# A change to a kernel

A Trainium2 kernel in Tile. Each change is traced through the code before it is run; then its result is given, and at the end why.

## The inputs

From the reference program:

~~~python
D_MODEL = 2048
BATCH = 1
SEQ = 256
DEPTH = 1
EPS = 1e-6
NEG = -1e30
Q_BLOCK = 128
MLA_HEADS = 8
MLA_Q_LORA = 512
MLA_KV_LORA = 256
MLA_NOPE = 128
MLA_ROPE = 64
MLA_V = 128
ROPE_THETA = 10000.0
NSA_HEADS = 16
NSA_GROUPS = 2
NSA_HPG = NSA_HEADS // NSA_GROUPS
NSA_DK = 64
CMP_LEN = 32
CMP_STRIDE = 16
CMP_HIDDEN = 128
SLC_LEN = 64
SLC_TOPK = 16
WINDOW = 512
FORCE_SCORE = 1e4
MIX_WIDTH = MLA_HEADS * MLA_V + NSA_HEADS * NSA_DK
IN_SIZES = (MLA_Q_LORA, MLA_KV_LORA, MLA_ROPE, NSA_HEADS * NSA_DK) + (NSA_GROUPS * NSA_DK,) * 6 + (3 * NSA_HEADS,)
IN_COLS = sum(IN_SIZES)
D_FF = -(-8 * D_MODEL // (3 * 256)) * 256
kernel_name = 'hybrid_mla_nsa_parallel_heads'
_drawn_inputs = setup_inputs
def setup_inputs(seed: int = 0) -> dict:
    key = jax.random.key(seed)
    ks = jax.random.split(key, 24)
    f32 = jnp.float32
    def nrm(k, shape, fan_in):
        return jax.random.normal(k, shape, f32) * (fan_in ** -0.5)
    def gain(k, shape):
        return 1.0 + 0.01 * jax.random.normal(k, shape, f32)
    L = DEPTH
    return {
        'x': jax.random.normal(ks[0], (BATCH, SEQ, D_MODEL), f32),
        'attn_norm_g': gain(ks[1], (L, D_MODEL)),
        'w_in': nrm(ks[2], (L, D_MODEL, IN_COLS), D_MODEL),
        'mla_q_norm_g': gain(ks[3], (L, MLA_Q_LORA)),
        'mla_kv_norm_g': gain(ks[4], (L, MLA_KV_LORA)),
        'w_uq': nrm(ks[5], (L, MLA_Q_LORA, MLA_HEADS * (MLA_NOPE + MLA_ROPE)), MLA_Q_LORA),
        'w_uk': nrm(ks[6], (L, MLA_KV_LORA, MLA_HEADS * MLA_NOPE), MLA_KV_LORA),
        'w_uv': nrm(ks[7], (L, MLA_KV_LORA, MLA_HEADS * MLA_V), MLA_KV_LORA),
        'cmp_pos_k': 0.1 * jax.random.normal(ks[8], (L, CMP_LEN, NSA_DK), f32),
        'cmp_pos_v': 0.1 * jax.random.normal(ks[9], (L, CMP_LEN, NSA_DK), f32),
        'w_cmp_k1': nrm(ks[10], (L, CMP_LEN * NSA_DK, CMP_HIDDEN), CMP_LEN * NSA_DK),
        'w_cmp_k2': nrm(ks[11], (L, CMP_HIDDEN, NSA_DK), CMP_HIDDEN),
        'w_cmp_v1': nrm(ks[12], (L, CMP_LEN * NSA_DK, CMP_HIDDEN), CMP_LEN * NSA_DK),
        'w_cmp_v2': nrm(ks[13], (L, CMP_HIDDEN, NSA_DK), CMP_HIDDEN),
        'w_o': nrm(ks[14], (L, MIX_WIDTH, D_MODEL), MIX_WIDTH),
        'ffn_norm_g': gain(ks[15], (L, D_MODEL)),
        'w_gate': nrm(ks[16], (L, D_MODEL, D_FF), D_MODEL),
        'w_up': nrm(ks[17], (L, D_MODEL, D_FF), D_MODEL),
        'w_down': nrm(ks[18], (L, D_FF, D_MODEL), D_FF),
        'final_norm_g': gain(ks[19], (D_MODEL,)),
    }
def setup_inputs(seed=0):
    import zlib
    import numpy as np
    out = dict(_drawn_inputs(seed))
    spreads = {}
    factors = {'attn_norm_g': 8.0,
     'mla_q_norm_g': 8.0,
     'mla_kv_norm_g': 8.0,
     'cmp_pos_k': 8.0,
     'ffn_norm_g': 30.265,
     'final_norm_g': 33.868,
     'cmp_pos_v': 8.0}
    for name, (base, spread) in spreads.items():
        noise = np.random.default_rng([zlib.crc32(name.encode()), seed]).standard_normal(out[name].shape)
        drawn = base * np.exp(spread * noise) if base else spread * noise
        out[name] = jnp.asarray(drawn.astype(out[name].dtype))
    for name, factor in factors.items():
        out[name] = (out[name] * factor).astype(out[name].dtype)
    return out
~~~

## The kernel

This version passes the check below. Parts that the changes do not touch are left out, as marked.

~~~python
from contextlib import ExitStack
import numpy as np
import concourse.bass as bass
import concourse.tile as tile
from concourse import mybir
from concourse._compat import with_exitstack
F32 = mybir.dt.float32
F32R = mybir.dt.float32r
BF16 = mybir.dt.bfloat16
AF = mybir.ActivationFunctionType
ALU = mybir.AluOpType
AX = mybir.AxisListType
P = 128
S = 256
D = 2048
KD = D // P
FF = 5632
NF = FF // P
NFH = NF // 2
EPS = 1e-6
NEG = -1e30
C_Q, C_KV, C_KR, C_NQ = 0, 512, 768, 832
C_KC, C_VC, C_KS, C_VS, C_KW, C_VW, C_G = 1856, 1984, 2112, 2240, 2368, 2496, 2624
G1W = 880
# ... lines 25 to 30 stand in the diff
        return [("w", k) for k in keys]
    def A(name, i):
        return [(name, i, 0), (name, i, 1)]
    s += [("rb0",)] + w(("q", 0, 0)) + [("gates",)] + w(("q", 0, 1), ("w1k", 0), ("q", 1, 0))
    s += [("rope_k",)] + w(("w1k", 1), ("q", 1, 1), ("w1v", 0), ("cq", 0, 0))
    s += [("ck",)] + w(("w1v", 1), ("cq", 0, 1))
    extra = [A("cq", 1), A("cq", 2), A("cq", 3), A("ckv", 0), A("ckv", 1), [("uk", 0)],
             [("uk", 1), ("uv", 0), ("uv", 1)], [("uq", 0), ("uq", 1), ("uq", 2)],
             [("woN", 0, 0), ("uq", 3), ("woN", 0, 1)]]
    after = {(0, 3): [("cv",)], (3, 0): [("ssq", "q")], (3, 3): [("rb", "q")],
             (5, 0): [("ssq", "kv")], (5, 1): [("rb", "kv")], (8, 0): [("rope", 0)], (8, 1): [("rope", 1)]}
    late = []
    for p in range(9):
        d = (A("q", p + 2) if p + 2 < 8 else []) + extra[p]
        if p < 8:
            s += [("qk", p, 0)]
        for i, k in enumerate(d):
# ... lines 48 to 58 left out
            s += after.get((p, i), [])
    s += [("mqk", 0)]
    extra = [[("woN", 0, 2), ("woN", 0, 3)]]
    for dg in range(1, 4):
        extra += [([("uq", 3 + dg)] if dg < 3 else []) + [("woN", dg, 0), ("woN", dg, 1)],
                  [("woN", dg, 2), ("woN", dg, 3)]]
    for m in range(1, 8):
        d = extra[m - 1]
        s += w(d[0]) + (late if m == 1 else []) + [("mqk", m), ("mt", m - 1)] + w(*d[1:]) + [("mpv", m - 1)]
    s += w(("woM", 0, 0)) + [("mt", 7)] + w(("woM", 0, 1)) + [("mpv", 7)] + w(("woM", 0, 2), ("woM", 0, 3))
    for dg in range(1, 4):
        s += w(("woM", dg, 0), ("woM", dg, 1)) + [("tp", dg - 1)] + w(("woM", dg, 2), ("woM", dg, 3))
    for h in range(2):
        for f in range(h * NFH, (h + 1) * NFH):
            if f == 0:
                s += w(("gate", 0, 0), ("up", 0, 0)) + [("tp", 3)] + w(("gate", 1, 0), ("up", 1, 0))
# ... lines 75 to 122 stand in the diff
                    nc.vector.tensor_sub(lo[:, c0:c2], raw[:, c0:c2], hi[:, c0:c2].bitcast(F32))
                    if c2 < c1:
# ... lines 125 to 135 stand in the diff
def layer_kernel(ctx: ExitStack, tc: tile.TileContext, a: dict, out: bass.AP):
    nc = tc.nc
    order = plan()
    i_w = [i for i, k in enumerate(order) if k[0] != "g1"][0]
    def wsrc(i):
# ... lines 141 to 147 stand in the diff
    cst1 = cp.tile([P, 544], F32, name="cst1")
    ident, maskf, w2 = cst1[:, 0:128], cst1[:, 128:256], cst1[:, 256:384]
    VM = cst1[:, 384:448].rearrange("p (t h c) -> p t h c", t=2, h=2)
    VV = cst1[:, 448:512].rearrange("p (t h c) -> p t h c", t=2, h=2)
    posk, posv = cst1[:, 512:528], cst1[:, 528:544]
    cst2 = cp.tile([P, 640], F32, name="cst2")
    perm, cosT, sinT = cst2[:, 0:128], cst2[:, 128:384], cst2[:, 384:640]
    dummy = cp.tile([P, 2], F32, name="dummy")
    half = cp.tile([P, 2], F32, name="half")
    ones = cp.tile([P, 1], F32, name="ones")
    x = cp.tile([P, 2, D], F32, name="x")
    RB = cp.tile([P, S], F32, name="RB")
    RBq = cp.tile([P, S], F32, name="RBq")
    RBkv = cp.tile([P, S], F32, name="RBkv")
# ... lines 162 to 168 stand in the diff
    nc.scalar.activation(dummy, half, AF.Exp)
    def rms_rstd(dst, ss, n):
        nc.vector.tensor_scalar(dst, ss, 1.0 / n, EPS, op0=ALU.mult, op1=ALU.add)
        nc.gpsimd.tensor_tensor(dst, dst, half, op=ALU.pow)
    def bcast_rows(dst, col, ps):
        for t in range(2):
            nc.tensor.transpose(ps[:, t * P:(t + 1) * P], col[:, t:t + 1].to_broadcast([P, P]), ident)
        nc.scalar.copy(dst, ps[:, 0:S])
    def mmA(ps, hi, lo, act, start, stop):
        nc.tensor.matmul(ps[0:hi.shape[1], :], hi, act, start=start, stop=False)
        nc.tensor.matmul(ps[0:hi.shape[1], 0:S], lo, act[:, 0, :], start=False, stop=stop)
    def mm3(ps, hi, lo, act, start, stop):
        nc.tensor.matmul(ps, hi, act[:, 0, :], start=start, stop=False)
        nc.tensor.matmul(ps, hi, act[:, 1, :], start=False, stop=False)
        nc.tensor.matmul(ps, lo, act[:, 0, :], start=False, stop=stop)
    ps = ctx.enter_context(tc.tile_pool(name="ps", bufs=1, space=bass.MemoryType.PSUM))
    def bank(tag, name):
        return ps.tile([P, 512], F32, tag=tag, name=name, bufs=2 if tag in ("ds", "PT") else 1)
    def bank2(name):
        return ps.tile([P, 2, 512], F32, tag="S1", name=name)
    ctx.enter_context(tc.manual_schedule(engines={mybir.EngineType.PE}))
    steps = iter(program())
# ... lines 191 to 196 stand in the diff
    def evac(pt, rb, name, rows=P, tag="u"):
        u = ap.tile([P, S], F32, tag=tag, name=f"u_{name}", bufs=2 if tag == "u" else 1)
        nc.vector.tensor_mul(u[:rows], pt[:rows, 0:S], rb[:rows])
        return u
    def evac2(pt, rb, name):
        u = ap.tile([P, 2, S], F32, tag="scr", name=f"u_{name}", bufs=3)
        nc.vector.tensor_mul(u, pt.rearrange("p (a c) -> p a c", a=2), rb[:, None, :].to_broadcast([P, 2, S]))
        return u
    hT = hp.tile([P, KD, 2, S], F32R, tag="big", name="hT")
    KS = [ap.tile([P, KSW], F32R, name=f"KS{g}") for g in range(2)]
    KA = [ap.tile([P, KSW], F32R, name=f"KA{g}") for g in range(2)]
    ps_k = [bank("ds", "ps_kc"), bank("ds", "ps_vc"), bank("S0", "ps_krg")]
    s1 = bank2("ps_kskw")
    ps_k += [s1[:, 0, :], s1[:, 1, :]]
    ps_v = [bank("PT", "ps_v0"), bank("PT", "ps_v1")]
    cols = [(0, 128), (128, 256), (256, 368), (368, 496), (496, 624)]
    def after(dst):
        nc.gpsimd.tensor_copy(dst, lo[:, 0:1].bitcast(F32))
    xcs = {}
    for k in range(KD):
        if k in (0, 1, 6, 10):
            c0 = (k + 3) // 4 * 4 if k < 6 else k + 2
            t = xcs[c0] = ap.tile([P, 4, S], F32, tag="xt", name=f"xt{c0}", bufs=2)
            if k == 0:
                nc.sync.dma_start(t[:, 0:1, :], a["xT"][:, 0:1, :])
                W._dma(1)
                nc.sync.dma_start(t[:, 1:4, :], a["xT"][:, 1:4, :])
            else:
                after(t[:, 0, 0:1])
                nc.sync.dma_start(t, a["xT"][:, c0:c0 + 4, :])
        xc = xcs[k - k % 4]
        if k == 3:
            after(cst1[:, 0:1])
            nc.sync.dma_start(cst1, a["c1"])
        if k in (5, 7, 9, 11):
            i = (k - 5) // 2
            t, xs = i // 2, slice(i % 2 * 1024, i % 2 * 1024 + 1024)
            after(x[:, t, xs.start:xs.start + 1])
            nc.sync.dma_start(x[:, t, xs], a["x"][:, t, xs])
        if k == 13:
            after(cst2[:, 0:1])
            nc.sync.dma_start(cst2, a["c2"])
        if k == 14:
            nc.vector.tensor_copy(identb, ident)
            nc.vector.tensor_copy(maskb, maskf[:, None, :].to_broadcast([P, 2, P]))
            for g in range(2):
                nc.gpsimd.dma_start(KA[g][64:70, :], a["augk"])
            for t in range(2):
                for i in range(4):
                    square_sum(t, i)
            nc.vector.tensor_reduce(ssq[:, 1, :, 0], ssq[:, 0, :, :], axis=AX.X, op=ALU.add)
            rms_rstd(rstd[:, 0, :], ssq[:, 1, :, 0], D)
        nc.scalar.activation(hT[:, k, 0, :], xc[:, k % 4, :], AF.Copy, scale=gcols[:, k:k + 1])
# ... lines 250 to 256 stand in the diff
        for t in range(2):
            h_, l_ = hT[:, k, 0, t * P:(t + 1) * P], hT[:, k, 1, t * P:(t + 1) * P]
            nc.tensor.matmul(ps_v[t][:, 0:S], h_, hi[:, 624:880], start=st, stop=False)
            nc.tensor.matmul(ps_v[t][:, 0:S], h_, lo[:, 624:880], start=False, stop=False)
            nc.tensor.matmul(ps_v[t][:, 0:S], l_, hi[:, 624:880], start=False, stop=sp)
    assert next(steps) == ("rb0",)
    bcast_rows(RB, rstd[:, 0, :], bank("O", "ps_rb"))
    kc = evac(ps_k[0], RB, "kc")
    vc = evac(ps_k[1], RB, "vc")
    krg = evac(ps_k[2], RB, "krg", rows=112, tag="krg")
    def blocks_of(src, pos, name):
        t = ap.tile([P, 768], F32, tag="e", name=f"bl_{name}", bufs=4)
        bl = t[:, 0:512].rearrange("p (j g c) -> p j g c", j=16, g=2)
        k2 = t[:, 512:768].rearrange("p (g m) -> p g m", g=2)
        nc.gpsimd.memset(t[:, 0:512], 0.0)
        for g in range(2):
            for l in range(2):
                nc.scalar.copy(k2[64 * l:64 * l + 64, g, :], src[64 * g:64 * g + 64, l:S:2])
        for g in range(2):
            for j in (0, 8):
                nc.gpsimd.tensor_tensor(bl[:, j:j + 8, g, 0:15],
                                        k2[:, g, j:j + 120].rearrange("p (c l) -> p l c", l=8),
                                        pos[:, j:j + 8, None].to_broadcast([P, 8, 15]), op=ALU.add)
        return bl
    def put_keys(u, off, name):
        khi = ap.tile([P, S], F32R, tag="scr", name=f"kh_{name}", bufs=3)
        nc.scalar.copy(khi, u)
        kv = [t.rearrange("p (a c) -> p a c", a=2)[:, :, off:off + P] for t in KS]
        ka = [t.rearrange("p (a c) -> p a c", a=2)[:, :, off:off + P] for t in KA]
        for g in range(2):
            r = slice(64 * g, 64 * g + 64)
# ... lines 288 to 290 left out
            nc.scalar.copy(kv[g][64:128], hv)
# ... lines 292 to 296 left out
    for t in range(2):
        vf = ap.tile([P, S], F32, tag="u", name=f"vf{t}", bufs=2)
        nc.vector.tensor_scalar(vf, ps_v[t][:, 0:S], rstd[:, 0, t:t + 1], None, op0=ALU.mult)
        vf4 = vf.rearrange("p (b c) -> p b c", b=4)
        nc.scalar.copy(V[:, t, :, 0, :], vf4)
        nc.vector.tensor_sub(V[:, t, :, 1, :], vf4, V[:, t, :, 0, :].bitcast(F32))
    def do_gates():
        gp = bank("S0", "ps_g")
        for t in range(2):
            nc.tensor.transpose(gp[:, t * P:t * P + 112], krg[0:112, t * P:(t + 1) * P], ident[0:112, 0:112])
        nc.scalar.activation(gates, gp[:, 0:S].rearrange("p (t c) -> p t c", t=2)[:, :, 64:112], AF.Exp, scale=-1.0)
        nc.vector.tensor_scalar(gates, gates, 1.0, None, op0=ALU.add)
# ... lines 309 to 316 left out
    st = {}
    def compress_hidden(which, j, w):
        if j == 0:
            st["h" + which] = bank("PT" if which == "k" else "O", f"ps_h{which}")
# ... lines 321 to 323 left out
        if j == 1:
# ... lines 325 to 327 left out
            nc.scalar.activation(e, hid, AF.Exp, scale=-1.0)
            nc.vector.tensor_scalar(e, e, 1.0, None, op0=ALU.add)
# ... lines 330 to 332 left out
    def compress_keys():
        o = st["hk"][:, 256:512]
        nc.tensor.matmul(o[0:64, 0:32], w2[:, 0:64], st["hsk"], start=True, stop=True)
        for g in range(2):
            src = o[0:64, 16 * g:16 * g + 16]
            nc.scalar.copy(KS[g][0:64, 256:272], src)
            nc.scalar.copy(KS[g][64:128, 256:272], src)
            nc.vector.tensor_sub(KA[g][0:64, 256:272], src, KS[g][0:64, 256:272].bitcast(F32))
    def compress_values():
# ... lines 342 to 345 left out
        for g in range(2):
            src = o[0:16, 64 * g:64 * g + 64]
            for r in (0, 64):
                nc.scalar.copy(VCS[g][r:r + 16, 0, :], src)
            nc.vector.tensor_sub(VCS[g][32:48, 0, :], src, VCS[g][0:16, 0, :].bitcast(F32))
    def nsa_q(p, pt):
# ... lines 352 to 354 left out
        u = evac(pt, RB, f"q{p}")
        nc.scalar.copy(qs[0:64, 0, :], u[0:64])
        nc.scalar.copy(qs[64:128, 1, :], u[64:128])
# ... lines 358 to 360 left out
        nc.scalar.copy(qa[0:64, 1, :], qs[64:128, 1, :].bitcast(F32))
        st["q", p] = qs, qa
    def nsa_scores(p, hh):
# ... lines 364 to 368 left out
        s0 = bank("S0", f"s0_{h}")
        s1 = bank2(f"s1_{h}")
        q0, q1 = slice(0, P), slice(P, S)
# ... lines 372 to 374 left out
        nc.tensor.matmul(s1[:, 0, 0:272], qs[:, hh, q1], KS[g][:, 0:272], start=True, stop=False)
        nc.tensor.matmul(s1[:, 0, 0:272], qa[0:70, hh, q1], KA[g][0:70, 0:272], start=False, stop=True)
        nc.tensor.matmul(s1[:, 1, 0:256], qs[:, hh, q1], KS[g][:, 272:528], start=True, stop=False)
        nc.tensor.matmul(s1[:, 1, 0:256], qa[0:70, hh, q1], KA[g][0:70, 272:528], start=False, stop=False)
        nc.tensor.matmul(s1[:, 1, 0:256], identb, maskb, start=False, stop=True)
# ... lines 380 to 382 left out
        v1 = s1[:, :, 0:256].rearrange("p b (r k) -> p r b k", r=2)
        nc.vector.tensor_reduce(nm[:, 0, :], v0, axis=AX.X, op=ALU.max)
        nc.vector.tensor_reduce(nm[:, 1, :], v1, axis=AX.XY, op=ALU.max)
        nc.vector.tensor_scalar(nm, nm, -NSA_SCALE, None, op0=ALU.mult)
        nc.vector.tensor_add(sc[:, 0, hh, :], s0[:, 256:272], VM[:, 0, 0, :])
        nc.vector.tensor_add(sc[:, 1, hh, :], s1[:, 0, 256:272], VM[:, 1, 0, :])
        e = ap.tile([P, 768], F32, tag="e", name=f"e{h}", bufs=4)
        for r in range(2):
            nc.scalar.activation(e[:, r * P:(r + 1) * P], v0[:, r, :], AF.Exp, bias=nm[:, 0, r:r + 1],
                                 scale=NSA_SCALE, accum_out=ls[:, 0, r:r + 1])
        for r in range(2):
            ev = e[:, S + r * S:S + (r + 1) * S].rearrange("p (b k) -> p b k", b=2)
            nc.scalar.activation(ev, v1[:, r, :, :], AF.Exp, bias=nm[:, 1, r:r + 1],
                                 scale=NSA_SCALE, accum_out=ls[:, 1, r:r + 1])
        nc.vector.reciprocal(ls, ls)
        nc.vector.tensor_mul(ls, ls, gates[:, :, 3 * h + 1:3 * h + 3])
        for r in range(2):
            w = e[:, r * P:(r + 1) * P]
            nc.scalar.activation(w, w, AF.Copy, scale=ls[:, 0, r:r + 1])
            w = e[:, S + r * S:S + (r + 1) * S]
            nc.vector.tensor_scalar(w, w, ls[:, 1, r:r + 1], None, op0=ALU.mult)
        st["e", p, hh] = e
        if hh == 1:
            mc = ap.tile([P, 2, 2], F32, tag="mc", name=f"mc{p}", bufs=2)
            lc = ap.tile([P, 2, 2], F32, tag="lc", name=f"lc{p}", bufs=2)
            nc.vector.tensor_reduce(mc, sc, axis=AX.X, op=ALU.max)
            nc.vector.tensor_tensor(sc, sc, mc[:, :, :, None].to_broadcast([P, 2, 2, 16]), op=ALU.subtract)
            nc.scalar.activation(sc, sc, AF.Exp, scale=NSA_SCALE)
            nc.vector.tensor_reduce(lc, sc, axis=AX.X, op=ALU.add)
            nc.vector.reciprocal(lc, lc)
            nc.vector.tensor_mul(lc, lc, gates[:, :, 6 * p:6 * p + 6:3])
            nc.vector.tensor_tensor(sc, sc, lc[:, :, :, None].to_broadcast([P, 2, 2, 16]), op=ALU.mult)
            q = PCE[p % 2]
            nc.scalar.copy(q[:, :, :, 0:16], sc)
# ... lines 417 to 419 left out
    def nsa_transpose(p, r):
        ph = ap.tile([P, 2, 384], F32R, tag="ph", name=f"ph{p}_{r}", bufs=2)
        pl = ap.tile([P, 2, 384], F32R, tag="pl", name=f"pl{p}_{r}", bufs=2)
        for hh in range(2):
            pt = bank("PT", f"pt{p}_{r}_{hh}")
            e = st["e", p, hh]
            for i, c in enumerate((r * P, S + r * S, S + r * S + P)):
                nc.tensor.transpose(pt[:, i * P:(i + 1) * P], e[:, c:c + P], ident)
            nc.scalar.copy(ph[:, hh, :], pt[:, 0:384])
            nc.vector.tensor_sub(pl[:, hh, :], pt[:, 0:384], ph[:, hh, :].bitcast(F32))
        st["pt", p, r] = ph, pl
    def nsa_pv(p, r):
        g = p // 4
        if r == 0:
            st["o"] = ps.tile([P, 2, S], F32, tag="O", name=f"o{p}")
        o = st["o"]
        ph, pl = st["pt", p, r]
        for c in range(2):
            v = V[:, c, 2 * r + g].rearrange("p a d -> p (a d)")
            cs = slice(0, S) if c == 0 else slice(S, 384)
# ... lines 440 to 442 left out
    def cmp_transpose(p):
        sc = PCE[p % 2].bitcast(F32)
        pc = bank("O", f"pc{p}")
# ... lines 446 to 448 left out
        nc.scalar.copy(PCT, pc[0:80, :])
    def cmp_pv(p):
# ... lines 451 to 454 left out
        nc.scalar.copy(u[0:64], o[64:128, 0, :])
        nc.scalar.copy(u[64:128], o[0:64, 1, :])
        for hh in range(2):
            rr = slice(64 * hh, 64 * hh + 64)
            nc.vector.tensor_add(u[rr], o[rr, hh, :], u[rr])
        split(oT[:, 8 + p, 0, :], oT[:, 8 + p, 1, :], u)
# ... lines 461 to 465 left out
    QR = oT[:, 4:8]
    def split(dh, dl, u, eng=nc.vector):
        nc.scalar.copy(dh, u)
        eng.tensor_sub(dl, u, dh.bitcast(F32))
    def latent(pt, dst, i, gi, name):
        u = evac(pt, RB, name)
        g = gcols[:, gi:gi + 1]
        if i == 0:
            nc.scalar.activation(sqs[:, 0, :], u, AF.Square)
        else:
            nc.scalar.activation(sqs[:, 1, :], u, AF.Square)
            nc.gpsimd.tensor_add(sqs[:, 0, :], sqs[:, 0, :], sqs[:, 1, :])
        nc.scalar.activation(dst[:, i, 0, :], u, AF.Copy, scale=g)
        nc.vector.scalar_tensor_tensor(dst[:, i, 1, :], u, g, dst[:, i, 0, :].bitcast(F32),
                                       op0=ALU.mult, op1=ALU.subtract)
    def latent_sum(name):
        which, n = (1, 512) if name == "q" else (2, 256)
        sp = bank("ds", f"ps_ss{name}")
        for t in range(2):
            nc.tensor.matmul(sp[:, t:t + 1], sqs[:, 0, t * P:(t + 1) * P], ones, start=True, stop=True)
        rms_rstd(rstd[:, which, :], sp[:, 0:2], n)
    def latent_rows(name):
        which, rb = (1, RBq) if name == "q" else (2, RBkv)
        bcast_rows(rb, rstd[:, which, :], bank("ds", f"ps_rb{name}"))
    def rope_key():
        rp = bank("S0", "ps_ropek")
# ... lines 492 to 496 left out
        split(KRH[0:64], KRL[0:64], t[0:64])
        nc.scalar.copy(KRH[64:128], KRH[0:64].bitcast(F32))
        nc.vector.tensor_copy(KRL[64:128], KRL[0:64].bitcast(F32))
    def rope_queries(j):
        u = st["qr", j]
        if j == 0:
            st["rope"] = bank2("ps_ropeq")
# ... lines 504 to 511 left out
        nc.scalar.copy(q[0:64, :, 0, :], u[0:64])
        nc.scalar.copy(q[64:128, :, 1, :], u[64:128])
        nc.vector.tensor_sub(q[64:128, :, 0, :], u[0:64], q[0:64, :, 0, :].bitcast(F32))
        nc.vector.tensor_sub(q[0:64, :, 1, :], u[64:128], q[64:128, :, 1, :].bitcast(F32))
    def mla_scores(m):
        hh, qn, qr = m % 2, st["qn", m], QR[:, m // 2]
        sb = bank("S0", f"ms_{m}")
        hr = slice(64 * hh, 64 * hh + 64)
        for t, sv in ((0, sb[:, 0:P]), (1, sb[:, P:384])):
            q_ = slice(t * P, (t + 1) * P)
# ... lines 522 to 530 left out
        nc.vector.tensor_reduce(nm[:, 0, 0:1], sb[:, 0:P], axis=AX.X, op=ALU.max)
        nc.vector.tensor_reduce(nm[:, 0, 1:2], sb[:, P:384], axis=AX.X, op=ALU.max)
        nc.vector.tensor_scalar(nm[:, 0, :], nm[:, 0, :], -MLA_SCALE, None, op0=ALU.mult)
        e = ap.tile([P, 768], F32, tag="e", name=f"me{m}", bufs=4)
        for t, c in ((0, slice(0, P)), (1, slice(P, 384))):
            nc.scalar.activation(e[:, c], sb[:, c], AF.Exp, bias=nm[:, 0, t:t + 1], scale=MLA_SCALE,
                                 accum_out=ls[:, 0, t:t + 1])
        nc.vector.reciprocal(ls[:, 0, :], ls[:, 0, :])
        for t, c in ((0, slice(0, P)), (1, slice(P, 384))):
            nc.vector.tensor_scalar(e[:, c], e[:, c], ls[:, 0, t:t + 1], None, op0=ALU.mult)
        st["me", m] = e
    def mla_transpose(m):
        e = st["me", m]
        pt = bank("PT", f"mpt{m}")
        for i in range(3):
            nc.tensor.transpose(pt[:, i * P:(i + 1) * P], e[:, i * P:(i + 1) * P], ident)
        ph = ap.tile([P, 2, 384], F32R, tag="ph", name=f"mph{m}", bufs=2)
        pl = ap.tile([P, 2, 384], F32R, tag="pl", name=f"mpl{m}", bufs=2)
        split(ph[:, 0, :], pl[:, 0, :], pt[:, 0:384])
        st["mp", m] = ph, pl
    def mla_pv(m):
        ph, pl = st["mp", m]
        o = ps.tile([P, 2, S], F32, tag="O", name=f"mo{m}")
        mc = slice(m * P, (m + 1) * P)
        for c in range(2):
            cs = slice(0, S) if c == 0 else slice(S, 384)
# ... lines 557 to 560 left out
        split(oT[:, m, 0, :], oT[:, m, 1, :], o[:, 0, :])
    def transpose_x(dg):
        for k2 in range(2):
            tp = bank("S0" if k2 == 0 else "O", f"tp{dg}_{k2}")
            for kk in range(2):
                k = 4 * dg + 2 * k2 + kk
                for t in range(2):
                    nc.tensor.transpose(tp[:, kk * S + t * P:kk * S + (t + 1) * P], x[:, t, k * P:(k + 1) * P], ident)
            for kk in range(2):
                k = 4 * dg + 2 * k2 + kk
                g = gcols[:, 16 + k:17 + k]
                src = tp[:, kk * S:(kk + 1) * S]
                nc.scalar.activation(h2T[:, k, 0, :], src, AF.Copy, scale=g)
                nc.vector.scalar_tensor_tensor(h2T[:, k, 1, :], src, g, h2T[:, k, 0, :].bitcast(F32),
                                               op0=ALU.mult, op1=ALU.subtract)
    def w_in_block(key, w):
        name, i, j = key
        hi, lo = w
        if j == 0:
            st["in"] = bank("O" if (name, i) == ("q", 0) else "ds", f"ps_{name}{i}")
        for kk in range(8):
            k, c = 8 * j + kk, slice(kk * P, (kk + 1) * P)
            mm3(st["in"][:, 0:S], hi[:, c], lo[:, c], hT[:, k], k == 0, k == KD - 1)
        if j == 1:
            if name == "q":
                nsa_q(i, st["in"])
            elif name == "cq":
# ... lines 588 to 590 left out
    def w_uk(j, w):
        hi, lo = w
        for i in range(2):
            m = 4 * j + 2 * i
            pt = bank("ds", f"ps_kn{m}")
            for b in range(2):
                for k in range(2):
                    c = slice((4 * i + 2 * b + k) * P, (4 * i + 2 * b + k + 1) * P)
                    mm3(pt[:, b * S:(b + 1) * S], hi[:, c], lo[:, c], ckvT[:, k], k == 0, k == 1)
            u = evac2(pt, RBkv, f"kn{m}")
            split(KN[:, m:m + 2, 0, :], KN[:, m:m + 2, 1, :], u, nc.gpsimd)
    def w_uv(j, w):
        hi, lo = w
        for t in range(2):
            pt = bank("ds", f"ps_mv{j}{t}")
            for k in range(2):
                h_, l_ = ckvT[:, k, 0, t * P:(t + 1) * P], ckvT[:, k, 1, t * P:(t + 1) * P]
                wh, wl = hi[:, k * 512:(k + 1) * 512], lo[:, k * 512:(k + 1) * 512]
                nc.tensor.matmul(pt, h_, wh, start=k == 0, stop=False)
                nc.tensor.matmul(pt, h_, wl, start=False, stop=False)
                nc.tensor.matmul(pt, l_, wh, start=False, stop=k == 1)
            vf = ap.tile([P, 512], F32, tag="scr", name=f"mvf{j}{t}", bufs=3)
            cs = slice(j * 512, (j + 1) * 512)
            nc.scalar.activation(vf, pt, AF.Copy, scale=rstd[:, 2, t:t + 1])
            split(VMM[:, t, 0, cs], VMM[:, t, 1, cs], vf, nc.gpsimd)
    def w_uq(j, w):
        hi, lo = w
        pt = bank("ds" if j < 3 else "S0" if j == 3 else "PT", f"ps_uq{j}")
        for b in range(2):
            for k in range(4):
                c = slice((4 * b + k) * P, (4 * b + k + 1) * P)
                mm3(pt[:, b * S:(b + 1) * S], hi[:, c], lo[:, c], cqT[:, k], k == 0, k == 3)
        u = evac2(pt, RBq, f"uq{j}")
        if j < 2:
            st["qr", j] = u
        else:
            for b in range(2):
                m = 2 * (j - 2) + b
                qn = ap.tile([P, 2, S], F32R, tag="qa" if b else "qs", name=f"qn{m}", bufs=2)
                split(qn[:, 0, :], qn[:, 1, :], u[:, b, :])
                st["qn", m] = qn
    def w_o(key, w):
        name, dg, j = key
        hi, lo = w
        c0 = 2 * j + (8 if name == "woN" else 0)
        if j == 0:
            if dg % 2 == 0:
                st["wo"] = [bank("ds", f"{name}{dg}_{t}") for t in range(2)]
            else:
                b = bank2(f"{name}{dg}")
                st["wo"] = [b[:, 0, :], b[:, 1, :]]
        pts = st["wo"]
        for k in range(2):
            wh, wl = hi[:, k * 512:(k + 1) * 512], lo[:, k * 512:(k + 1) * 512]
            for t in range(2):
                h_, l_ = oT[:, c0 + k, 0, t * P:(t + 1) * P], oT[:, c0 + k, 1, t * P:(t + 1) * P]
                first, last = j == 0 and k == 0, j == 3 and k == 1
                nc.tensor.matmul(pts[t], h_, wh, start=first, stop=False)
                nc.tensor.matmul(pts[t], h_, wl, start=False, stop=False)
                nc.tensor.matmul(pts[t], l_, wh, start=False, stop=last)
        if j == 3:
            for t in range(2):
                xs = x[:, t, dg * 512:(dg + 1) * 512]
                nc.vector.tensor_add(xs, xs, pts[t])
            if name == "woM":
                for t in range(2):
                    square_sum(t, dg)
    KN = VMM = h2T = None
    W.share = 256
    for step in steps:
        op, args = step[0], step[1:]
        if op == "w":
            key = args[0]
            n = key[0]
            if n == "gate":
                break
            if n == "uk" and KN is None:
                big = hp.tile([P, KD, 2, S], F32R, tag="big", name="kn_v")
                KN = big[:, 0:8]
# ... lines 670 to 676 stand in the diff
                compress_hidden(n[2], key[1], w)
            elif n in ("woN", "woM"):
                w_o(key, w)
            else:
                {"uk": w_uk, "uv": w_uv, "uq": w_uq}[n](key[1], w)
        else:
            {"gates": do_gates, "rope_k": rope_key, "ck": compress_keys, "cv": compress_values,
             "ssq": latent_sum, "rb": latent_rows, "rope": rope_queries, "qk": nsa_scores, "t": nsa_transpose,
             "pv": nsa_pv, "tc": cmp_transpose, "pvc": cmp_pv, "mqk": mla_scores, "mt": mla_transpose,
             "mpv": mla_pv, "tp": transpose_x}[op](*args)
    def gate_up(key, w):
# ... lines 688 to 716 stand in the diff
            nc.scalar.copy(t2[:, b, :], pt[:, S:])
# ... lines 718 to 725 stand in the diff
            step = next(steps)
            if step[0] == "rb2":
# ... lines 728 to 788 stand in the diff
    w_in, w_o = inp["w_in"][0], inp["w_o"][0]
    g1 = np.concatenate([w_in[:, C_KC:C_KC + 128], w_in[:, C_VC:C_VC + 128], w_in[:, C_KR:C_KR + 64],
                         w_in[:, C_G:C_G + 48], w_in[:, C_KS:C_KS + 128], w_in[:, C_KW:C_KW + 128],
                         w_in[:, C_VS:C_VS + 128], w_in[:, C_VW:C_VW + 128]], axis=1).reshape(KD, P, G1W)
    uq = inp["w_uq"][0].reshape(512, 8, 192)
    uqs = [uq[:, 2 * j:2 * j + 2, 128:].reshape(512, 128) for j in range(4)] + [uq[:, m, :128] for m in range(8)]
    uk, uv = inp["w_uk"][0], inp["w_uv"][0]
    w1 = {n: inp["w_cmp_" + n + "1"][0].reshape(16, P, P).transpose(1, 0, 2).reshape(P, 2048) for n in "kv"}
    order = [k for k in plan() if k[0] != "g1"]
    w = np.empty((len(order), P, 1024), np.float32)
    base = {"q": C_NQ, "cq": C_Q, "ckv": C_KV}
    for i, k in enumerate(order):
        n = k[0]
# ... lines 802 to 804 left out
        elif n in ("w1k", "w1v"):
            w[i] = w1[n[2]][:, k[1] * 1024:(k[1] + 1) * 1024]
        elif n == "uk":
            w[i] = np.concatenate([_chunks(uk, 0, 2, m * P, (m + 1) * P) for m in range(4 * k[1], 4 * k[1] + 4)], 1)
        elif n == "uv":
            w[i] = _chunks(uv, 0, 2, 512 * k[1], 512 * k[1] + 512)
        elif n == "uq":
            w[i] = np.concatenate([_chunks(uqs[b], 0, 4, 0, P) for b in (2 * k[1], 2 * k[1] + 1)], 1)
        elif n == "woN":
            w[i] = _chunks(w_o, 8 + 2 * k[2], 10 + 2 * k[2], 512 * k[1], 512 * k[1] + 512)
        elif n == "woM":
            w[i] = _chunks(w_o, 2 * k[2], 2 * k[2] + 2, 512 * k[1], 512 * k[1] + 512)
        elif n in ("gate", "up"):
            w[i] = _chunks(inp["w_" + n][0], 8 * k[2], 8 * k[2] + 8, k[1] * P, (k[1] + 1) * P)
        elif n == "down":
            r = k[1] * NFH + 2 * k[3]
# ... lines 821 to 823 left out
    return g1, w
# ... lines 825 to 827 left out
def _constants():
# ... lines 829 to 853 left out
    one = np.ones(KSW)
    c["augk"] = np.stack([pos, one, one, pos, one, one]).astype(np.float32)
# ... lines 856 to 858 left out
    sl = slope - sh
    rows = []
    for s_ in (sh, sl):
        st = -s_[:, None] * t[None, :]
# ... lines 863 to 866 left out
def kernel(**inputs):
# ... lines 868 to 872 left out
    arr["g1"], arr["w"] = _pack(inp)
    x0 = inp["x"][0]
    arr["xT"] = x0.T.reshape(KD, P, S).transpose(1, 0, 2)
    arr["x"] = x0.reshape(2, P, D).transpose(1, 0, 2)
# ... lines 877 to 881 left out
    arr["gfin"] = np.broadcast_to(inp["final_norm_g"][None, :], (P, D))
    pv = [np.ascontiguousarray(arr.pop(n)).reshape(P, -1) for n in
          ("ident", "maskf", "w2", "VM", "VV", "posk", "posv", "perm", "cosT", "sinT")]
    arr["c1"], arr["c2"] = np.concatenate(pv[:7], 1), np.concatenate(pv[7:], 1)
# ... lines 886 to 889 left out
    out = nc.dram_tensor("out_0_dram", (1, S, D), mybir.dt.from_np(np.dtype("float32")), kind="ExternalOutput").ap()
# ... lines 891 to 894 left out
~~~

## The check

Each version is built for the chip and then run in the instruction-level simulator with its race detector on. The run must end, and the outputs must be finite and agree with the reference within bounds. A version can fail by a data race, a semaphore race, a deadlock, NaN or inf, wrong values, a read of memory that it has not written, or a refusal by the build. The simulator fills memory that was never written with NaN and refuses most reads of bytes that still belong to an earlier tile. Tile gives a tile its slot at its first write; tiles of one tag take their slots in the order in which the code first writes them, while other ready work may be reordered; a deadlock over slots is found when the kernel is built.

## Change 1, to the kernel above

~~~diff
--- before.py
+++ after.py
@@ -25,6 +25,13 @@
 KSW = 544
 MLA_SCALE = 192.0 ** -0.5
 NSA_SCALE = 0.125
+NS = 3
+UNITS = ("B11", "P1", "P3", "P2", "B22", "P4", "B21")
+LOADS = {"B11": (0, 0), "P1": (0, 1), "P3": (1, 1), "P4": (1, 0)}
+SUMS = {"P1": ("B11", "B12"), "P3": ("B12", "B22"), "P2": ("P1", "B22"), "P4": ("P2", "B21")}
+RAW_OF = {"B11": "B11", "P1": "B12", "P3": "B22", "P4": "B21"}
+A11, A12, A22, S1, S2, S3, S4 = range(7)
+PRODUCT = {"B11": (A11, 1), "P1": (S1, 5), "P3": (S3, 7), "P2": (S2, 6), "B22": (S4, 3), "P4": (A22, 4), "B21": (A12, 2)}
 def program():
     s = [("w", ("g1", k)) for k in range(KD)]
     def w(*keys):
@@ -75,48 +82,95 @@
                 s += [("rb2",)] + w(("gate", 0, 1), ("up", 0, 1), ("gate", 1, 1), ("up", 1, 1))
             elif f > 1:
                 s += w(*A("gate", f), *A("up", f))
-        s += [("w", ("down", h, dg, j)) for dg in range(4) for j in range(NFH // 2)]
+        for p in range(2):
+            for i in range(NS):
+                s += [("sw", u, h, p, i) for u in UNITS]
+            for j in range(2 * NS, NFH // 2):
+                s += w(("down", h, 2 * p, j), ("down", h, 2 * p + 1, j))
     return s
+def loads(step):
+    if step[0] == "w":
+        return [step[1]]
+    if step[0] == "sw" and step[1] in LOADS:
+        u, h, p, i = step[1:]
+        r, c = LOADS[u]
+        return [("down", h, 2 * p + c, 2 * i + r)]
+    return []
 def plan():
-    return [k[1] for k in program() if k[0] == "w"]
+    return [k for s in program() for k in loads(s)]
 def width(key):
     return G1W if key[0] == "g1" else 1024
 class Stream:
     DMA_AHEAD = 3
     SPLIT_AHEAD = 2
-    def __init__(self, nc, pool, order, src):
-        self.nc, self.pool, self.order, self.src = nc, pool, order, src
-        self.raw, self.done = {}, {}
-        self.nd = self.ns = self.nu = 0
+    SUM_AHEAD = 4
+    def __init__(self, nc, pool, src):
+        self.nc, self.pool, self.src = nc, pool, src
+        self.units = [s for s in program() if s[0] in ("w", "sw")]
+        self.order = plan()
+        self.raw, self.done, self.parts, self.live = {}, {}, {}, set()
+        self.nd = self.ns = self.nu = self.nr = self.na = 0
         self.cuts = {0: (0, 368, G1W)}
-        self.apart = {}
         self.share = 0
+        self.raws = (pool, "wraw", 3)
     def _dma(self, upto):
         while self.nd < min(upto, len(self.order)):
             i = self.nd
             w = width(self.order[i])
-            t = self.pool.tile([P, 1024], F32, tag="wraw", name=f"wraw{i}", bufs=self.DMA_AHEAD)
+            pool, tag, bufs = self.raws
+            if i - bufs in self.live:
+                return
+            t = pool.tile([P, 1024], F32, tag=tag, name=f"wraw{i}", bufs=bufs)
             cut = self.cuts.get(i, (0, w))
             for c0, c1 in zip(cut, cut[1:]):
                 self.nc.sync.dma_start(t[:, c0:c1], self.src(i)[:, c0:c1])
             self.raw[i] = t
+            self.live.add(i)
             self.nd += 1
+    def _take(self):
+        i = self.nr
+        self.nr += 1
+        self._dma(i + 1)
+        return i, self.raw.pop(i)
+    def _spent(self, at, *names):
+        for n in names:
+            self.live.discard(self.parts.pop((at, n, "i")))
+    def _sum(self, upto):
+        while self.na < min(upto, len(self.units)):
+            u = self.units[self.na]
+            if u[0] == "w":
+                self.parts[self.na] = self._take()
+            else:
+                what, at = u[1], u[2:]
+                if what in RAW_OF:
+                    r = RAW_OF[what]
+                    self.parts[at, r, "i"], self.parts[at, r] = self._take()
+                if what in SUMS:
+                    x, y = (self.parts[at, n] for n in SUMS[what])
+                    t = self.parts[at, what] = self.pool.tile([P, 1024], F32, tag="wraw", name=f"{what}_{self.na}", bufs=3)
+                    eng = self.nc.vector if what == "P2" else self.nc.gpsimd
+                    eng.tensor_add(t, x, y)
+                    if what == "P3":
+                        self._spent(at, "B12")
+                self.parts[self.na] = None, self.parts[at, what]
+            self.na += 1
     def _split(self, upto):
         nc = self.nc
-        while self.ns < min(upto, len(self.order)):
-            i = self.ns
-            self._dma(i + 1)
-            raw = self.raw.pop(i)
-            if self.order[i][0] in ("w1k", "w1v"):
+        while self.ns < min(upto, len(self.units)):
+            i, u = self.ns, self.units[self.ns]
+            self._sum(i + 1)
+            n, raw = self.parts.pop(i)
+            if u[0] == "w":
+                self.live.discard(n)
+            elif u[1] in ("B11", "B22", "B21"):
+                self._spent(u[2:], u[1])
+            if u[0] == "w" and u[1][0] in ("w1k", "w1v"):
                 self.done[i] = raw
             else:
-                w = width(self.order[i])
-                if i in self.apart:
-                    hi, lo = (self.apart[i].tile([P, 1024], F32R, name=f"w{n}{i}") for n in ("hi", "lo"))
-                else:
-                    hi, lo = (self.pool.tile([P, 1024], F32R, tag=f"w{n}", name=f"w{n}{i}", bufs=3)
-                              for n in ("hi", "lo"))
-                cut = self.cuts.get(i, (0, w))
+                w = width(u[1]) if u[0] == "w" else 1024
+                hi = self.pool.tile([P, 1024], F32R, tag="whi", name=f"whi{i}", bufs=4)
+                lo = self.pool.tile([P, 1024], F32R, tag="wlo", name=f"wlo{i}", bufs=3)
+                cut = self.cuts.get(n, (0, w))
                 for c0, c1 in zip(cut, cut[1:]):
                     nc.scalar.copy(hi[:, c0:c1], raw[:, c0:c1])
                     c2 = c1 - self.share
@@ -125,11 +179,12 @@
                         nc.gpsimd.tensor_sub(lo[:, c2:c1], raw[:, c2:c1], hi[:, c2:c1].bitcast(F32))
                 self.done[i] = (hi, lo)
             self.ns += 1
-    def get(self, key):
+    def get(self, *unit):
         i = self.nu
-        assert self.order[i] == key, (self.order[i], key)
+        assert self.units[i] == unit, (self.units[i], unit)
         self.nu += 1
-        self._dma(i + self.DMA_AHEAD)
+        self._dma(self.nr + self.DMA_AHEAD)
+        self._sum(i + (self.SUM_AHEAD if unit[0] == "sw" else self.SPLIT_AHEAD))
         self._split(i + self.SPLIT_AHEAD)
         return self.done.pop(i)
 @with_exitstack
@@ -141,7 +196,7 @@
         return a["g1"][i] if i < i_w else a["w"][i - i_w]
     cp = ctx.enter_context(tc.tile_pool(name="consts", bufs=1))
     wp = ctx.enter_context(tc.tile_pool(name="weights", bufs=1))
-    W = Stream(nc, wp, order, wsrc)
+    W = Stream(nc, wp, wsrc)
     gcols = cp.tile([P, 38], F32, name="gcols")
     identb = cp.tile([P, P], BF16, name="identb")
     maskb = cp.tile([P, 2, P], BF16, name="maskb")
@@ -162,7 +217,6 @@
     rstd = cp.tile([P, 4, 2], F32, name="rstd")
     ssq = cp.tile([P, 2, 2, 4], F32, name="ssq")
     gates = cp.tile([P, 2, 48], F32, name="gates")
-    oT = cp.tile([P, 16, 2, S], F32R, name="oT")
     nc.gpsimd.memset(half, -0.5)
     nc.gpsimd.memset(ones, 1.0)
     nc.sync.dma_start(gcols, a["gcols"])
@@ -191,6 +245,7 @@
     att = ctx.enter_context(ExitStack())
     hp = ctx.enter_context(tc.tile_pool(name="hT", bufs=1))
     ap = att.enter_context(tc.tile_pool(name="att", bufs=1))
+    oT = ap.tile([P, 16, 2, S], F32R, name="oT")
     def square_sum(t, i):
         sq = ap.tile([P, 512], F32, tag="scr", name="sq", bufs=3)
         nc.scalar.activation(sq, x[:, t, i * 512:(i + 1) * 512], AF.Square, accum_out=ssq[:, 0, t, i:i + 1])
@@ -250,7 +305,7 @@
         nc.vector.scalar_tensor_tensor(hT[:, k, 1, :], xc[:, k % 4, :], gcols[:, k:k + 1],
                                        hT[:, k, 0, :].bitcast(F32), op0=ALU.mult, op1=ALU.subtract)
         assert next(steps) == ("w", ("g1", k))
-        hi, lo = W.get(("g1", k))
+        hi, lo = W.get("w", ("g1", k))
         st, sp = k == 0, k == KD - 1
         for pt, (c0, c1) in zip(ps_k, cols):
             mm3(pt[0:c1 - c0, 0:S], hi[:, c0:c1], lo[:, c0:c1], hT[:, k], st, sp)
@@ -670,7 +725,7 @@
                 VMM = big[:, 8:16].rearrange("p (t s a) h c -> p t s (a h c)", t=2, s=2)
             if n == "woM" and h2T is None:
                 h2T = hp.tile([P, KD, 2, S], F32R, tag="big", name="h2T")
-            w = W.get(key)
+            w = W.get("w", key)
             if n in ("q", "cq", "ckv"):
                 w_in_block(key, w)
             elif n in ("w1k", "w1v"):
@@ -688,29 +743,29 @@
         n, f, j = key
         hi, lo = w
         if j == 0:
-            st[n, f] = bank("ds" if n == "gate" else "PT", f"{n}{f}")
+            tag = "PT" if n == "up" else "ds" if f < NFH else ("S0", "O")[f % 2]
+            st[n, f] = bank(tag, f"{n}{f}")
         for kk in range(8):
             k, c = 8 * j + kk, slice(kk * P, (kk + 1) * P)
             mmA(st[n, f], hi[:, c], lo[:, c], h2T[:, k], k == 0, k == KD - 1)
     W.share = 0
     while step[0] == "w":
-        gate_up(step[1], W.get(step[1]))
+        gate_up(step[1], W.get(*step))
         step = next(steps)
     transpose_x(*step[1:])
     nc.vector.tensor_reduce(ssq[:, 1, :, 0], ssq[:, 0, :, :], axis=AX.X, op=ALU.add)
     rms_rstd(rstd[:, 3, :], ssq[:, 1, :, 0], D)
     att.close()
     fp = ctx.enter_context(tc.tile_pool(name="ffn", bufs=1))
-    aT = fp.tile([P, NFH, 2, S], F32R, name="aT")
-    gfin = fp.tile([P, D], F32, name="gfin")
-    nc.gpsimd.dma_start(gfin, a["gfin"])
-    W.apart = {len(order) - 2: fp, len(order) - 1: fp}
-    def next_weights(*key):
-        assert next(steps) == ("w", key)
-        return W.get(key)
+    NN = NFH - 4 * NS
+    aN = fp.tile([P, NN, 2, S], F32R, name="aN")
+    aS = fp.tile([P, NS, 2, 2, 7, P], F32R, name="aS")
+    W.raws = (fp, "raw", 5)
+    def temp(name):
+        return fp.tile([P, 512], F32, tag="t", name=name, bufs=8)
     def activate(h, f):
-        t2 = fp.tile([P, 2, S], F32, tag="t2", name=f"t2_{h}_{f}", bufs=2)
-        u = fp.tile([P, 2, S], F32, tag="gu", name=f"u_{h}_{f}", bufs=2)
+        t2 = temp(f"t2_{h}_{f}").rearrange("p (b s) -> p b s", b=2)
+        u = temp(f"u_{h}_{f}").rearrange("p (b s) -> p b s", b=2)
         sl = fp.tile([P, S], F32, tag="sl", name=f"sl_{h}_{f}", bufs=2)
         for b, n in enumerate(("gate", "up")):
             pt = st[n, h * NFH + f]
@@ -718,8 +773,55 @@
             nc.vector.tensor_add(t2[:, b, :], pt[:, 0:S], t2[:, b, :])
         nc.gpsimd.tensor_mul(u, t2, RB[:, None, :].to_broadcast([P, 2, S]))
         nc.scalar.activation(sl, u[:, 0, :], AF.Silu)
-        nc.vector.tensor_mul(u[:, 1, :], sl, u[:, 1, :])
-        split(aT[:, f, 0, :], aT[:, f, 1, :], u[:, 1, :])
+        if f >= 4 * NS:
+            nc.vector.tensor_mul(u[:, 1, :], sl, u[:, 1, :])
+            split(aN[:, f - 4 * NS, 0, :], aN[:, f - 4 * NS, 1, :], u[:, 1, :])
+            return
+        v = fp.tile([P, S], F32, tag="av", name=f"av_{h}_{f}", bufs=4)
+        nc.vector.tensor_mul(v, sl, u[:, 1, :])
+        if f % 4 < 2:
+            st["a", f % 4] = v
+            return
+        one, two = st["a", f % 4 - 2], v
+        a11, a21, a12, a22 = one[:, 0:P], one[:, P:S], two[:, 0:P], two[:, P:S]
+        c = temp(f"c_{h}_{f}").rearrange("p (b s) -> p b s", b=4)
+        s1, s2, s3, s4 = (c[:, b, :] for b in range(4))
+        nc.gpsimd.tensor_sub(s1, a22, a21)
+        nc.gpsimd.tensor_sub(s3, a11, a21)
+        nc.gpsimd.tensor_add(s2, a11, s1)
+        nc.gpsimd.tensor_sub(s4, a12, s2)
+        dst = aS[:, f // 4, f % 2]
+        split(dst[:, 0, A11, :], dst[:, 1, A11, :], a11)
+        split(dst[:, 0, A12:A22 + 1, :], dst[:, 1, A12:A22 + 1, :], two.rearrange("p (b s) -> p b s", b=2))
+        split(dst[:, 0, S1:, :], dst[:, 1, S1:, :], c)
+    def mm_tile(pt, hi, lo, left, first, last):
+        for k in range(2):
+            wh, wl = hi[:, k * 512:(k + 1) * 512], lo[:, k * 512:(k + 1) * 512]
+            h_, l_ = left(k)
+            nc.tensor.matmul(pt, h_, wh, start=first and k == 0, stop=False)
+            nc.tensor.matmul(pt, h_, wl, start=False, stop=False)
+            nc.tensor.matmul(pt, l_, wh, start=False, stop=last and k == 1)
+    def final(t, done):
+        for dg in done:
+            xs = x[:, t, dg * 512:(dg + 1) * 512]
+            nc.scalar.activation(temp(f"fsq{dg}{t}"), xs, AF.Square, accum_out=ssq[:, 0, t, dg:dg + 1])
+            if dg < 2:
+                nc.gpsimd.tensor_mul(xs, xs, gfin[:, dg * 512:(dg + 1) * 512])
+        if done[-1] < 3:
+            return
+        r = rstd[:, 0, t:t + 1]
+        nc.vector.tensor_reduce(ssq[:, 1, t, 1:2], ssq[:, 0, t, :], axis=AX.X, op=ALU.add)
+        nc.vector.tensor_scalar(r, ssq[:, 1, t, 1:2], 1.0 / D, EPS, op0=ALU.mult, op1=ALU.add)
+        nc.gpsimd.tensor_tensor(r, r, half[:, 0:1], op=ALU.pow)
+        for dg in (0, 2, 1, 3):
+            c0, c1 = dg * 512, (dg + 1) * 512
+            xv = x[:, t, c0:c1]
+            if dg >= 2:
+                nc.vector.scalar_tensor_tensor(xv, xv, r, gfin[:, c0:c1], op0=ALU.mult, op1=ALU.mult)
+            else:
+                nc.scalar.activation(xv, xv, AF.Copy, scale=r)
+            nc.sync.dma_start(out[0, t * P:(t + 1) * P, c0:c1], xv)
+    gfin = None
     for h in range(2):
         done = 0
         while done < NFH:
@@ -728,61 +830,68 @@
                 bcast_rows(RB, rstd[:, 3, :], bank2("ps_rb2")[:, 0, :])
                 continue
             n, f, j = step[1]
-            gate_up(step[1], W.get(step[1]))
+            gate_up(step[1], W.get(*step))
             if (n, j) == ("up", 1):
                 activate(h, f - h * NFH)
                 done += 1
-        for dg in range(4):
-            if dg % 2 == 0:
-                dn = bank2(f"dn{h}_{dg}")
-                pts = [dn[:, 0, :], dn[:, 1, :]]
-            else:
-                pts = [bank("S0", f"dn{h}_{dg}_0"), bank("O", f"dn{h}_{dg}_1")]
-            last = h == 1 and dg == 3
-            ntile = NFH // 2
-            def down(t, j, w):
-                hi, lo = w
-                for k in range(2):
-                    f = 2 * j + k
-                    wh, wl = hi[:, k * 512:(k + 1) * 512], lo[:, k * 512:(k + 1) * 512]
-                    h_, l_ = aT[:, f, 0, t * P:(t + 1) * P], aT[:, f, 1, t * P:(t + 1) * P]
-                    nc.tensor.matmul(pts[t], h_, wh, start=f == 0, stop=False)
-                    nc.tensor.matmul(pts[t], h_, wl, start=False, stop=False)
-                    nc.tensor.matmul(pts[t], l_, wh, start=False, stop=f == NFH - 1)
-            held = []
-            for j in range(ntile):
-                w = next_weights("down", h, dg, j)
-                down(0, j, w)
-                if last and j >= ntile - 4:
-                    held.append((j, w))
-                else:
-                    down(1, j, w)
-            for t in range(2):
-                if t == 1:
-                    for j, w in held:
-                        down(1, j, w)
-                xs = x[:, t, dg * 512:(dg + 1) * 512]
-                nc.vector.tensor_add(xs, xs, pts[t])
-                if h == 0:
-                    continue
-                sq = fp.tile([P, 512], F32, tag="sq", name=f"fsq{dg}{t}", bufs=2)
-                nc.scalar.activation(sq, xs, AF.Square, accum_out=ssq[:, 0, t, dg:dg + 1])
-                if not last:
-                    nc.gpsimd.tensor_mul(xs, xs, gfin[:, dg * 512:(dg + 1) * 512])
-                    continue
-                r = rstd[:, 0, t:t + 1]
-                nc.vector.tensor_reduce(ssq[:, 1, t, 1:2], ssq[:, 0, t, :], axis=AX.X, op=ALU.add)
-                nc.vector.tensor_scalar(r, ssq[:, 1, t, 1:2], 1.0 / D, EPS, op0=ALU.mult, op1=ALU.add)
-                nc.gpsimd.tensor_tensor(r, r, half[:, 0:1], op=ALU.pow)
-                for c0, c1 in ((0, 512), (512, 1024), (1024, 1536), (1536, 2048)):
-                    xv = x[:, t, c0:c1]
-                    if c0 == 1536:
-                        nc.vector.scalar_tensor_tensor(xv, xv, r, gfin[:, c0:c1], op0=ALU.mult, op1=ALU.mult)
-                    elif c0 == 512:
-                        nc.scalar.activation(xv, xv, AF.Copy, scale=r)
+        W.DMA_AHEAD = 5
+        if h == 1:
+            gfin = hp.tile([P, D], F32, tag="big", name="gfin")
+            nc.gpsimd.dma_start(gfin, a["gfin"])
+        for p in range(2):
+            two = bank2(f"m67_{h}{p}")
+            tags = ("S0", "O", "ds", "ds") if h == 0 else ("ds", "ds", "S0", "O")
+            m = {6: two[:, 0, :], 7: two[:, 1, :]}
+            m |= {n: bank(t, f"m{n}_{h}{p}") for n, t in zip((1, 5, 3, 4), tags)}
+            m |= {n: bank("PT", f"m{n}_{h}{p}") for n in (2, 8)}
+            cols = [slice((2 * p + c) * 512, (2 * p + c + 1) * 512) for c in range(2)]
+            x11, x12, x21, x22 = (x[:, t, c] for t in range(2) for c in cols)
+            for i in range(NS):
+                for unit in UNITS:
+                    step = next(steps)
+                    assert step == ("sw", unit, h, p, i)
+                    hi, lo = W.get(*step)
+                    form, to = PRODUCT[unit]
+                    mm_tile(m[to], hi, lo, lambda k: (aS[:, i, k, 0, form, :], aS[:, i, k, 1, form, :]), i == 0,
+                            i == NS - 1 and to in (1, 5, 6, 7))
+            e, u, v, w = (temp(f"e{n}_{h}{p}") for n in range(4))
+            nc.scalar.copy(e, m[1])
+            nc.gpsimd.tensor_add(x11, x11, e)
+            nc.vector.tensor_sub(u, e, m[6])
+            nc.vector.tensor_add(w, u, m[5])
+            nc.gpsimd.tensor_sub(x12, x12, w)
+            nc.vector.tensor_add(u, u, m[7])
+            nc.vector.tensor_add(v, u, m[5])
+            nc.gpsimd.tensor_add(x21, x21, u)
+            nc.gpsimd.tensor_sub(x22, x22, v)
+            def plain(t, c, j, w):
+                to = {(0, 0): 2, (0, 1): 3, (1, 0): 4, (1, 1): 8}[t, c]
+                mm_tile(m[to], *w, lambda k: tuple(aN[:, 2 * j - 4 * NS + k, b, t * P:(t + 1) * P] for b in range(2)),
+                        to == 8 and j == 2 * NS, j == NFH // 2 - 1)
+            end = h == 1 and p == 1
+            held, left = [], 2 * (NFH // 2 - 2 * NS)
+            for j in range(2 * NS, NFH // 2):
+                for c in range(2):
+                    step = next(steps)
+                    assert step == ("w", ("down", h, 2 * p + c, j))
+                    w = W.get(*step)
+                    plain(0, c, j, w)
+                    left -= 1
+                    if end and left < 3:
+                        held.append((c, j, w))
                     else:
-                        nc.vector.tensor_scalar(xv, xv, r, None, op0=ALU.mult)
-                    nc.sync.dma_start(out[0, t * P:(t + 1) * P, c0:c1], xv)
+                        plain(1, c, j, w)
+            nc.vector.tensor_add(x11, x11, m[2])
+            nc.vector.tensor_add(x12, x12, m[3])
+            if h == 1:
+                final(0, (2 * p, 2 * p + 1))
+            for b in range(2):
+                for c, j, w in held:
+                    if c == b:
+                        plain(1, c, j, w)
+                nc.vector.tensor_add((x21, x22)[b], (x21, x22)[b], m[4 if b == 0 else 8])
+                if h == 1:
+                    final(1, (2 * p + b,))
 def _chunks(w, k0, k1, c0, c1):
     return w[k0 * P:k1 * P, c0:c1].reshape(k1 - k0, P, c1 - c0).transpose(1, 0, 2).reshape(P, -1)
 def _pack(inp):
~~~

### Trace

1. Hunks in order.
 - Constants: seven units, loads, sums and forms.
 - `program`/`loads`/`plan`: "sw" steps replace most "down" steps.
 - `Stream`: `_take`, `_spent`, `_sum`, a `live` set; tag "wraw" also holds sums; "whi" 4 slots, "wlo" 3.
 - `oT` moves from `cp` to `ap`.
 - `W.get` takes a unit.
 - Gate banks: "ds" for h=0, "S0"/"O" for h=1.
 - `fp`: `aN`, `aS`, "raw", "t", "sl", "av"; `gfin` goes into hp tag "big".
 - `activate` builds the left forms; the down phase becomes products `m[1..8]`; `final` is new.

2. Names and indices. `LOADS` gives B11=(0,0), P1 loads (0,1), P3 (1,1), P4 (1,0), each as `("down", h, 2 * p + c, 2 * i + r)`. Tile j holds ff rows 2j and 2j+1, so group i covers f=4i..4i+3. In `activate`, f%4 of 0 or 1 stores `v`. f%4 of 2 or 3 takes `one = st["a", f % 4 - 2]` and writes `aS[:, f // 4, f % 2]`, so k=f%2 pairs with the k-th 512 columns of the weight tile. NFH=22, NS=3: f=12..21 go to `aN` indices 0..9. `plain` reads `2 * j - 4 * NS + k`, which is 0 at j=6 and 9 at j=10. All in range, all written earlier.

3. Is the algebra right? s1=a22-a21, s2=a11+a22-a21, s3=a11-a21, s4=a12-s2. The weights are P1=b11+b12, P3=b12+b22, P2=P1+b22, P4=P2+b21.
 - C11: m1+m2 = a11b11+a12b21.
 - C12: `x12 - w` gives -(m1-m6+m5), then +m3. m6-m5-m1 = a11b12+(a11+a22-a21)b22; adding s4·b22 leaves a11b12+a12b22.
 - C21: u=m1-m6+m7 = a21b11-a22P2; adding m4=a22(P2+b21) leaves a21b11+a22b21.
 - C22: v=u+m5 = -a21b12-a22b22, and `tensor_sub(x22, x22, v)` adds it back with the right sign.
 
 The form order in `c` (s1,s2,s3,s4) matches slots 3..6, and `two` as two halves matches slots 1 and 2.

4. Accumulation flags. Products start at `i == 0` and k==0 only. 1, 5, 6 and 7 stop at i=2; 2, 3 and 4 stay open and close in `plain` at j=10; 8 starts at j=6 by `to == 8 and j == 2 * NS`. Each has a bank to itself: S1 holds 6 and 7 as two banks; S0, O, two ds and two PT hold the rest, eight in all. The Trainium skill says a first matmul clears bits over its own bank and written quadrants, so the open groups do not disturb each other.

5. The held tail. `left` begins at 10; the last three gets, (c=1,j=9), (0,10), (1,10), are held for t=1. b=0 runs (0,10), which stops m4; b=1 runs j=9 then j=10, which stops m8. Held tiles need 3 "whi" and 3 "wlo" slots, and no later unit asks for one. That fits exactly.

6. Can `_take` find its raw missing? `_dma` returns early if `i - bufs in live`, and `self.raw.pop(i)` would then raise KeyError.
 - Weight phase, get(i): units up to i are already taken and split, so nr=i+1 and the furthest load is i+3; i+3-3=i is no longer live.
 - "sw" phase: load order is B11,B12,B22,B21. B12' looks back to B11, B22' to B12 (spent at P3), B21' to B22, B11' to the B21 one more group back. Taking P4' (unit 12) happens in get(9), after unit 9 is split, while B22 is unit 4.
 - At the switch from three to five, i-5 is older than i-3, hence also spent.
 
 No missing raw results.

7. `_spent` ordering. B11 after a "w" unit: get(last up) sums and splits through B11 only, so B11 leaves `live` before the P1 sum is written, which reads `parts[at, "B11"]` afterwards. Could a new raw overwrite it? That raw waits for release, which depends on all accessors including the P1 sum. P1 needs B12, an earlier load, so no cycle. B22 is spent at its own split, after P3 and P2; B21 is loaded at P4 and split one unit later. The keys agree: `(at, n, "i")`.

8. Slot cycles on "wraw". Sums are first written P1,P3,P2,P4 over three slots. P4 needs P1 or P3 released. P1 is released by its split and the P2 sum; P2 needs only P1 and B22. Splits need whi/wlo slots freed by earlier products. Nothing waits on a later unit. With w1k the raw itself is the operand; its slot's next load waits on matmuls of unit i, which need nothing from that load.

9. Other tags. "av" has 4: f=4 needs the f=0 tile, whose last reads are in f=2's forms. "t" has 8; activations use two or three, the combine four, with writes e,u,w,v, fewer than the 8 slots. `gfin` reuses "big" (8 KiB in a 32 KiB slot) after the last h=1 gate/up, when `h2T` has no later reader. Its first use is in `final` at h=1.

10. PSUM tags between phases. Gates at h=1 take S0 and O, freed by m1 and m5 of h=0,p=1; ups take PT, freed by the adds of m2 and m8. h=1 swaps m1/m5 to ds and m3/m4 to S0/O. Across p, m1's new bank waits for `nc.scalar.copy(e, m[1])` or the final adds, all fed by earlier matmuls. No cycle.

11. Operands. GpSimd sums, forms and x updates use SBUF only. The vector ops take at most one PSUM input each, as `tensor_sub(u, e, m[6])`. All start at partition 0.

12. `final`. t=0, dg 0..1 are squared then multiplied by gfin at p=0. At p=1 all four columns of `ssq[:, 0, t, :]` exist before the reduce; dg<2 is scaled by r, dg>=2 by r and gfin. Squares read x before the gfin multiply in code order. For t=1 the calls (2,) then (3,) close the same way.

13. Space. fp: aN 20 + aS 42 + raw 20 + t 16 + sl 2 + av 4 = 104 KiB; with wp 40, big 32 and visible consts about 25, near 201, below the old down phase (about 207 by the same printed tiles). The attention phase grows by one 4 KiB "whi" slot, since `oT` only moves. Its total cannot be formed because several tiles are left out; this stays the open risk.

14. `oT` lifetime: its last read is woM dg=3, before the gates and `att.close()`. The lines between its old and new place that are left out cannot be checked.

15. Weighing: no ordering, value or index fault was found. The riskiest new access is the P1 sum reading B11 after `_spent`, closed by release waiting on every accessor. The forecast is a pass, with a refusal for space in the attention phase as the main alternative.

Verdict before the run: it passes the check (chance of passing: 80 in 100).

### Result

The version passed the check.

## Why change 1 passed

A near version deadlocked:

~~~text
DeadlockException: Deadlock detected!
Tile wlo389_10625 (needed by I-10627, InstTensorTensor from kernel.py::164) is waiting for a slot of tag 'wlo' of pool 'weights' (bufs=3); all of that tag's slots are held by wlo386_10589, wlo387_10605, wlo388_10615.
If the tiles on a line above must be live at the same time, raise bufs= for their tag or give some of them another tag.
  line 986, in kernel: with _tile.TileContext(nc, schedule_with_timeline_sim=True) as tc:
~~~

From that version to this one (the hunks that bear on the fault; 8 others are left out):

~~~diff
--- before.py
+++ after.py
@@ -857,5 +870,5 @@
                         to == 8 and j == 2 * NS, j == NFH // 2 - 1)
             end = h == 1 and p == 1
-            held = []
+            held, left = [], 2 * (NFH // 2 - 2 * NS)
             for j in range(2 * NS, NFH // 2):
                 for c in range(2):
@@ -864,5 +877,6 @@
                     w = W.get(*step)
                     plain(0, c, j, w)
-                    if end and j >= NFH // 2 - 2:
+                    left -= 1
+                    if end and left < 3:
                         held.append((c, j, w))
                     else:
~~~

The place most likely to break is the end of the last down pass. There `held` keeps weight tiles for the second row tile until the first is finished, and tag "wlo" has `bufs=3`.

`left` starts at `2 * (NFH // 2 - 2 * NS)` = 10 and drops before each test. `end and left < 3` is therefore true for three tiles: (c=1, j=9), (0,10) and (1,10). Tile (0,9) runs both row tiles at once and frees its slot, so (1,10) gets one.

The near version tested `j >= NFH // 2 - 2`, which holds all four tiles of j=9 and j=10. `program()` yields 390 units, so 386 to 389 are exactly those four. The message shows it: wlo386, wlo387 and wlo388 hold every slot, and wlo389 waits. PE is scheduled in code order by `manual_schedule`, and the held second-row products stand after the first-row product that needs wlo389. So no slot can come free. "whi" has four slots, which fits the message naming only "wlo".

The deciding rule is in the code and the message: tiles live together must not exceed `bufs`. Eight other hunks between the two versions are not printed, but the message points only at tag "wlo".

On a chip. No chip run of this version is shown, and a pass in the simulator leaves that open.

The trace in hindsight. Step 5 decided it: it counted `left` down from 10, found three held tiles, and set them against three "wlo" slots with no later request. The near run's message confirms that this was the binding limit. One point of step 14 is false: no line between the old and the new place of `oT` is left out, since each is printed or stands in the diff. The other steps hold. The pass settles step 13's open space doubt for the attention phase, where left-out tiles kept the total from being formed. Step 15 ranked the P1 sum's read of B11 as the riskiest access; the near run shows the exact fit in step 5 was the tighter place.

To carry over. When a loop keeps tiles back for use after later tiles of the same tag, count the held tiles at the last trip against `bufs`, including the tile still being requested. Do it per tag, since the "hi" and "lo" halves may have different slot counts.
